# A change to a kernel

A Trainium2 kernel in Tile. Each change is traced through the code before it is run; then its result is given, and at the end why.

## The inputs

From the reference program:

~~~python
D_MODEL = 1024
BATCH = 1
SEQ = 512
DEPTH = 2
CHUNK = 64
N_META = 16
Q_BLOCK = 128
HEAD_DIM = 64
DIFF_WIDTH = D_MODEL // 2
FOX_WIDTH = D_MODEL - DIFF_WIDTH
DIFF_HEADS = DIFF_WIDTH // (2 * HEAD_DIM)
FOX_HEADS = FOX_WIDTH // HEAD_DIM
ROT_DIM = HEAD_DIM // 4
ROPE_THETA = 500000.0
RMS_EPS = 1e-6
SUBLN_EPS = 1e-5
COL_SIZES = (DIFF_WIDTH, DIFF_WIDTH, DIFF_WIDTH, DIFF_WIDTH,
             FOX_WIDTH, FOX_WIDTH, FOX_WIDTH, FOX_HEADS, FOX_WIDTH)
D_IN = 4 * DIFF_WIDTH + 4 * FOX_WIDTH + FOX_HEADS
DEPTH_2 = 1
MEM_LEN = 256
NSA_HEADS = 8
NSA_KV_HEADS = 2
NSA_GROUP = NSA_HEADS // NSA_KV_HEADS
SB_HEADS = 8
MIX_WIDTH = (NSA_HEADS + SB_HEADS) * HEAD_DIM
CMP_LEN = 32
CMP_STRIDE = 16
CMP_HIDDEN = 256
SEL_BLOCK = 64
SEL_TOPK = 16
WINDOW = 512
ROT_DIM_2 = HEAD_DIM // 4
MEM_HEADS = 4
D_FF = 2816
NORM_EPS = 1e-6
NEG = -1e30
FORCE_SCORE = 1e4
KV_W = NSA_KV_HEADS * HEAD_DIM
IN_COLS = sum(IN_SPLITS)
_drawn_inputs = setup_inputs
def setup_inputs(seed=0):
    out = dict(first_inputs(seed))
    for name, value in second_inputs(seed + 1).items():
        if name != "x":
            out[name + "_2"] = value
    return out
def setup_inputs(seed=0):
    import zlib
    import numpy as np
    out = dict(_drawn_inputs(seed))
    spreads = {}
    factors = {'forget_bias': 3.593,
     'subln_gain': 5.716,
     'nsa_q_norm_2': 8.0,
     'nsa_kc_norm_2': 8.0,
     'nsa_ks_norm_2': 8.0,
     'nsa_kw_norm_2': 8.0,
     'cmp_pos_k_2': 8.0,
     'cmp_pos_v_2': 3.254,
     'mem_x_norm_2': 8.0,
     'mem_kv_norm_2': 8.0,
     'mem_q_norm_2': 8.0,
     'mem_k_norm_2': 8.0,
     'ffn2_norm_2': 3.24}
    for name, (base, spread) in spreads.items():
        noise = np.random.default_rng([zlib.crc32(name.encode()), seed]).standard_normal(out[name].shape)
        drawn = base * np.exp(spread * noise) if base else spread * noise
        out[name] = __import__('jax').numpy.asarray(drawn.astype(out[name].dtype))
    for name, factor in factors.items():
        out[name] = (out[name] * factor).astype(out[name].dtype)
    return out
~~~

## The kernel

This version passes the check below. Parts that the changes do not touch are left out, as marked.

~~~python
import heapq
import math
from contextlib import ExitStack
import numpy as np
import concourse.bass as bass
import concourse.tile as tile
from concourse import mybir
from concourse.masks import make_identity
F32 = mybir.dt.float32
F32R = mybir.dt.float32r
BF16 = mybir.dt.bfloat16
I32 = mybir.dt.int32
AF = mybir.ActivationFunctionType
ALU = mybir.AluOpType
AX = mybir.AxisListType
PSUM = bass.MemoryType.PSUM
NEG = -1.0e30
AHEAD = 2
MEM_AB, MEM_STEP, MEM_PRI = 3000.0, 1289.1, 300
SB_FIRST = 1
PT_ACT = (0, 2)
RATIO1 = 2.6
LEFT0 = (9, 9, 9, 0, 0)
LEFT1 = (9, 4, 9, 9, 9)
RL0, RL1, ML0, ML1 = 1.5, 1.5, 2253.99, 2253.99
OPENS = (3, 2)
OPEN_B = 3
CMP_PRI = 300
ATT_PRI = 300
WIDE = (False, True)
EVP = 400
CMP_LAT, MIN_STEP, MIN_STEP2 = 1210.79, 2253.99, 642.83
RAW, W32 = 2, 2
PS_MM, PS_S, PS_T = 3, 2, 2
LAT_EV, LAT_AB, LAT_BC, LAT_RS, LAT_SQ, LAT_HN = 1198.41, 4638.24, 1494.88, 2534.34, 1669.91, 4000.0
RATIO, RATIO_NSA, RATIO_SB = 2.6, 1.3, 1.63
T = 512
NM = 16
TT = T + NM
KD = 8
SEG1 = [(0, 264), (264, 528)]
SEG2 = [(0, 512)]
SEGX = [(16, 528)]
XT = [(NM + 128 * t, 128) for t in range(4)]
FREQS = [1.0, 0.1939227432012558, 0.03760603070259094, 0.007292664609849453,
         0.0014142135623842478, 0.00027424818836152554, 5.3182957344688475e-05,
         1.0313385246263351e-05]
UNITS = [("d", i) for i in range(4)] + [("f", i) for i in range(4)]
COLS = {"dq": 0, "dk": 512, "dv": 1024, "dg": 1536, "fq": 2048, "fk": 2560, "fv": 3072, "fg": 3592}
GA0 = (0, 2, 2, 1, 1, 0, 0, 2)
GA1 = (0, 2, 2, 1, 1, 0, 0, 2)
MEM_AT = (3, 5)
ROUNDS = ((0, 8), (8, 8), (16, 6))
# ... lines 54 to 59 stand in the diff
def shape_constants():
    half = 8
    inv = (1.0 / (np.float32(500000.0) ** (np.arange(0, 16, 2, dtype=np.float32) / np.float32(16)))).astype(np.float32)
    ang = np.arange(TT, dtype=np.float32)[:, None] * inv[None, :]
    rope = np.zeros((128, 2, TT), np.float32)
    rope[:, 0] = 1.0
    for b in (0, 64):
        rope[b:b + half, 0] = np.cos(ang).T
        rope[b + half:b + 2 * half, 0] = np.cos(ang).T
        rope[b:b + half, 1] = -np.sin(ang).T
        rope[b + half:b + 2 * half, 1] = np.sin(ang).T
    i = np.arange(128)[:, None]
    j = np.arange(128)[None, :]
    mask = np.zeros((128, 3, 128), np.float32)
    mask[:, 0][(j // 64) > (i // 64)] = NEG
    mask[:, 1][j > i] = NEG
    mask[:, 2][j >= i] = NEG
    tq = np.arange(T).reshape(4, 128).T
    n = np.arange(32)
    ok = (16 * n + 31)[None, None, :] <= tq[:, :, None]
    ok[:, :, 31] = False
    cmpm = np.zeros((128, 2, 4, 32), np.float32)
    cmpm[:, 0] = ok
    cmpm[:, 1] = np.where(ok, 0.0, NEG)
    sel = np.zeros((128, 8, 128), np.float32)
    for g in range(3):
        for h in range(8):
            sel[32 * g + h, h] = 1.0
    freq = np.broadcast_to(np.asarray(FREQS, np.float32), (128, 8))
    parts = {"rope": rope, "mask": mask, "cmp": cmpm, "sel": sel, "freq": freq}
    return np.ascontiguousarray(np.concatenate([parts[n].reshape(128, -1) for n, _ in CONSTS], axis=1))
def layer_order(l):
    o = []
    gates = [(u + "g", i) for u, i in UNITS]
    for n, (u, i) in enumerate(UNITS):
        o += [(u + x, i) for x in "vkq"]
        for _ in range((GA0, GA1)[l][n]):
            o.append(gates.pop(0))
    return o + [("o", d) for d in range(KD)]
class Stream:
    def __init__(self, net, pool, plan, ahead):
        self.net, self.pool, self.plan, self.ahead = net, pool, plan, ahead
        self.at = 0
        self.ready = {}
        self.used = 0
    def fill(self, n):
        nc = self.net.nc
# ... lines 107 to 118 left out
    def get(self, key, ahead=None):
        self.fill(self.used + 1 + (self.ahead if ahead is None else ahead))
        k, hi, lo = self.ready.pop(self.used)
        assert k == key, (k, key)
        self.used += 1
        return hi, lo
def weight_plan(A):
    plan = []
    def cut(key, src, cols, rows=None):
        r0, r1 = rows or (0, src.shape[0])
        plan.append((key, [src[r0:r1, cols[0]:cols[1]]], (r1 - r0) // 128, cols[1] - cols[0]))
# ... lines 130 to 166 left out
    for half in range(2):
        for c in range(2):
            rows, cols = 128 * half, slice(512 * c, 512 * c + 512)
            plan.append((("mix", "oa", half, c), [wo[r + rows:r + rows + 128, cols] for r in (0, 256)], 2, 512))
# ... lines 171 to 176 left out
class Prep:
    def __init__(self, net, gain, a, b):
        self.net, self.gain, self.a, self.b = net, gain, a, b
        self.X = [None] * KD
        self.ready = False
        self.R = None
    def split(self, d, a=None, b=None):
        net, n = self.net, self.b - self.a
        a, b = a or 0, b or n
        if a == 0:
            self.X[d] = net.parts_of(net.xp, f"x{d}", n)
        net.split(tuple(x[:, a:b] for x in self.X[d]), net.h[d][:, self.a + a:self.a + b], self.gain[:, d:d + 1])
class Net:
    def __init__(self, ctx, tc, A, out):
        self.ctx, self.tc, self.nc, self.A, self.out = ctx, tc, tc.nc, A, out
        self.cp = ctx.enter_context(tc.tile_pool(name="const", bufs=1))
        self.hp = ctx.enter_context(tc.tile_pool(name="resid", bufs=1))
        self.xp = ctx.enter_context(tc.tile_pool(name="xparts", bufs=1))
        self.small = ctx.enter_context(tc.tile_pool(name="small", bufs=6))
# ... lines 196 to 202 left out
    def ps_mm(self):
        return self.psum.tile([128, 512], F32, tag="mm", name="mm", bufs=PS_MM)
    def ps_s(self):
# ... lines 206 to 210 left out
    def at(self, delay, fn):
        self.seq += 1
        heapq.heappush(self.events, (self.clock + delay, self.seq, fn))
# ... lines 214 to 256 left out
    def dense(self, ps, m, W, c0, X, seg, ks=None):
# ... lines 258 to 261 left out
        for k in range(*(ks or (0, nk))):
            xh, xl = X(k)
# ... lines 264 to 268 left out
    def dense_tok(self, ps, Ws, c0, n, X, t0):
        k, nk = 0, sum(W[0].shape[1] for W in Ws)
        for hi, lo in Ws:
            for kk in range(hi.shape[1]):
                xh, xl = (x[:, t0:t0 + 128] for x in X(k))
# ... lines 274 to 279 left out
    def parts(self, key, n=2):
        return [self.ws.get(key + (k,)) for k in range(n)]
    def parts_of(self, pool, tag, n, bufs=1):
        return tuple(pool.tile([128, n], F32R, tag=tag + x, name=tag + x, bufs=bufs) for x in "hl")
    def split(self, dst, src, gain=None):
# ... lines 285 to 289 left out
        else:
            nc.scalar.activation(out=hi, in_=src, func=AF.Copy, scale=gain)
            self.ins.append(nc.vector.scalar_tensor_tensor(out=lo, in0=src, scalar=gain, in1=hi.bitcast(F32),
                                           op0=ALU.mult, op1=ALU.subtract).ins)
        return dst
    def stacks(self, pool, tag, shape, keys, bufs=2):
        S = [pool.tile([128, *shape], F32R, tag=f"{tag}{h}", name=f"{tag}{h}", bufs=bufs) for h in range(2)]
        return S, pool.tile([128, *shape], F32R, tag=tag + "l", name=tag + "l", bufs=bufs) if keys else None
    def stack(self, dst, src, cut):
        nc, v = self.nc, self.nc.vector
        S, L = dst
        for h in range(2):
            own, other = slice(64 * h, 64 * h + 64), slice(64 - 64 * h, 128 - 64 * h)
            hi = cut(S[h])[own]
            nc.scalar.activation(out=hi, in_=src[own], func=AF.Copy)
            if L is not None:
                v.tensor_copy(cut(S[h])[other], src[own])
            v.tensor_tensor(out=cut(S[h])[other] if L is None else cut(L)[own], in0=src[own], in1=hi.bitcast(F32),
                            op=ALU.subtract)
    def qk(self, out, Q, K, h, qc, kc, stop):
        own = slice(64 * h, 64 * h + 64)
        q = Q[0][h]
        self.mm(out, q[(slice(None), *qc)], K[0][h][(slice(None), *kc)], True, False)
        self.mm(out, q[(own, *qc)], K[1][(own, *kc)], False, stop)
    def rsqrt(self, dst, ms, n, p=128):
        v = self.nc.vector
        i = self.small.tile([128, n], I32, tag="rs_i", name="rs_i")
# ... lines 317 to 319 left out
        t, u, z = (self.small.tile([128, n], F32, tag=x, name=x)[:p] for x in ("rs_t", "rs_u", "rs_y"))
# ... lines 321 to 349 left out
    def setup(self):
# ... lines 351 to 371 left out
        with self.tc.tile_pool(name="setup", bufs=1) as sp:
# ... lines 373 to 375 left out
            xs.append(sp.tile([16, 1024], F32, name="xs4"))
# ... lines 377 to 395 left out
            pool = [self.ps_mm, self.ps_s]
            jk = sp.tile([128, 1024], F32, name="jk")
            def square(t):
                n = 128 if t < 4 else 16
                nc.scalar.activation(out=jk[:n], in_=xs[t][:n], func=AF.Square, accum_out=ms[:n, t:t + 1])
# ... lines 401 to 415 left out
            for nm, rows in (("final_gain", 8), ("ffn1_norm_2", 8), ("mix_norm_2", 8),
                             ("mem_x_norm_2", 8), ("mem_kv_norm_2", 8), ("ffn2_norm_2", 8), ("subln_gain", 2)):
                a = A[nm]
# ... lines 419 to 429 left out
            for i, nm in enumerate(("lambda_q1", "lambda_k1", "lambda_q2", "lambda_k2")):
                nc.sync.dma_start(lv[:, i, :], A[nm].rearrange("l d -> (l d)").partition_broadcast(128))
# ... lines 432 to 440 left out
            for nm, s in CONSTS[1:]:
                n = int(np.prod(s))
                cut[nm] = cst[:, o:o + n]
                o += n
            with self.tc.issue_after(self.ins[S_LATE]):
# ... lines 446 to 456 left out
                v.tensor_reduce(out=dots, in_=pr.rearrange("p a (l d) -> p a l d", l=2), axis=AX.X, op=ALU.add)
                nc.scalar.activation(out=dots, in_=dots, func=AF.Exp)
# ... lines 459 to 473 left out
    def norm_feed(self, P, d, a=0, b=None):
# ... lines 475 to 479 left out
        for i in range(1 if P.second is None else 2):
            kw = {} if i == 0 else {"scale": P.second[:, d:d + 1]}
# ... lines 482 to 494 left out
    def norm_end(self, P, token_r=None):
# ... lines 496 to 501 left out
        def sums():
            r = self.small.tile([128, 5], F32, tag="nr", name="nr", bufs=2)
            ms = self.small.tile([128, 5], F32, tag="nm_", name="nm_", bufs=2)
# ... lines 505 to 521 left out
            m2 = self.small.tile([128, 4], F32, tag="nm2_", name="nm2_", bufs=1)
            r2 = self.small.tile([128, 4], F32, tag="nr2", name="nr2", bufs=1)
# ... lines 524 to 539 left out
    def layer(self, l, P, nxt):
# ... lines 541 to 543 left out
        X, R = (lambda k: P.X[k]), P.R
        ws = self.ws
        with ExitStack() as st:
# ... lines 547 to 556 left out
            def evac(t, ps, kind, u, a, b):
# ... lines 558 to 565 left out
                nc.scalar.activation(out=t[:, a:b], in_=ps[:, :n], func=AF.Copy, scale=0.125 if kind == "q" else 1.0)
# ... lines 567 to 571 left out
            def proj(kind, u, i):
                W = ws.get((l, u + kind, i))
# ... lines 574 to 576 left out
                for seg in segs:
                    ps = (self.ps_s if first and kind in PK[l] else self.ps_mm)()
                    self.dense(ps, 128, W, 0, X, seg)
                    pend.append((ps, seg))
# ... lines 581 to 611 left out
            def scores(qT, kT, hh, t, mask, bias, tag, wide=False):
                q0, nq, n = geom(t)
                cuts = [(0, n)] if n <= 512 else [(0, n // 2), (n // 2, n)]
                P_ = ap.tile([128, TT], F32, tag=tag, name=tag, bufs=2)
                nm = self.small.tile([128, 2], F32, tag="nm", name="nm")
                ls = self.small.tile([128, 2], F32, tag="ls", name="ls")
                S = []
                for c, (a, b) in enumerate(cuts):
                    s = (self.ps_mm if wide and (c if len(cuts) == 2 else hh) else self.ps_s)()
                    S.append(s)
                    mms = []
                    w = b - a if nq < 128 else max(b - a, 256)
                    more = bias is not None or (b == n and mask is not None)
                    self.qk(s[:nq, :w], qT, kT, hh, [slice(q0, q0 + nq)], [slice(a, a + w)], not more)
                    if bias is not None:
                        mms.append((bias[:, :nq], self.ck[:, a:b], 0, b - a))
                    if b == n and mask is not None:
                        w = min(128, nq)
                        mms.append((self.identb[:nq, :nq], mask[:nq, :w], b - a - w, w))
                    for x, (lt, rh, o, w) in enumerate(mms):
                        self.mm(s[:nq, o:o + w], lt, rh, False, x == len(mms) - 1)
                    v.tensor_reduce(out=nm[:nq, c:c + 1], in_=s[:nq, :b - a], axis=AX.X, op=ALU.max, negate=True)
                if len(cuts) == 2:
                    v.tensor_tensor(out=nm[:nq, 0:1], in0=nm[:nq, 0:1], in1=nm[:nq, 1:2], op=ALU.min)
                for c, (a, b) in enumerate(cuts):
                    nc.scalar.activation(out=P_[:nq, a:b], in_=S[c][:nq, :b - a], func=AF.Exp, bias=nm[:nq, 0:1],
                                         accum_out=ls[:nq, c:c + 1])
                if len(cuts) == 2:
                    v.tensor_tensor(out=ls[:nq, 0:1], in0=ls[:nq, 0:1], in1=ls[:nq, 1:2], op=ALU.add)
                return P_, ls
# ... lines 642 to 645 left out
            def flip(P_, nq, t, dst):
# ... lines 647 to 650 left out
                for j in range(nb):
                    self.tr(ps[:, 128 * j:128 * j + nq], P_[:nq, NM + 128 * j:NM + 128 * j + 128])
                if nb == 4:
                    psm, o = self.ps_t(), 0
                self.tr(psm[:16, o:o + nq], P_[:nq, 0:NM])
# ... lines 656 to 662 left out
            def diff_unit(i, qT, kT, V, Vm):
                st = {"n": 0}
                On = ap.tile([128, 5, 128], F32, tag="On", name="On", bufs=1)
                ss = self.small.tile([128, 5], F32, tag="ss", name="ss")
                ri = self.small.tile([128, 5], F32, tag="ri", name="ri")
# ... lines 668 to 674 left out
                def a1(t):
# ... lines 676 to 679 left out
                    r1 = self.small.tile([128, 1], F32, tag="r1", name="r1")
                    v.reciprocal(out=r1[:nq], in_=l1[:nq, 0:1])
                    cc = self.small.tile([128, 1], F32, tag="cc", name="cc")
                    v.scalar_tensor_tensor(out=cc[:nq], in0=l0[:nq, 0:1], scalar=r1[:nq],
                                           in1=self.neglam[:nq, l:l + 1], op0=ALU.mult, op1=ALU.mult)
                    v.reciprocal(out=ri[:nq, c:c + 1], in_=l0[:nq, 0:1])
# ... lines 686 to 688 left out
                def b(t, P0):
                    _, nq, n = geom(t)
                    dst = flip_tiles(t)[0]
                    flip(P0, nq, t, dst)
                    self.at(LAT_BC, lambda: pv(t, *dst))
                def pv(t, PT, PTm):
# ... lines 695 to 703 left out
                    nc.scalar.activation(out=On[:nq, c, :], in_=o, func=AF.Copy, scale=ri[:nq, c:c + 1])
                    nc.scalar.activation(out=jk[:nq], in_=On[:nq, c, :], func=AF.Square, accum_out=ss[:nq, c:c + 1])
                    if t < 0:
                        del st["po"]
                    if t == 3:
                        rs = self.small.tile([128, 5], F32, tag="rss", name="rss")
                        v.tensor_scalar(out=ss, in0=ss, scalar1=1.0 / 128, scalar2=1e-5, op0=ALU.mult, op1=ALU.add)
                        self.rsqrt(rs, ss, 5)
                        for c in range(4):
                            nc.scalar.activation(out=On[:, c, :], in_=On[:, c, :], func=AF.Copy, scale=rs[:, c:c + 1])
# ... lines 714 to 717 left out
                def end():
# ... lines 719 to 722 left out
                    nc.scalar.activation(out=Or[:, NM:], in_=ps, func=AF.Copy, scale=self.subln[:, l:l + 1])
                    if not last:
                        ps = self.ps_t()
                        self.tr(ps[:, :16], On[:16, 4, :])
                        nc.scalar.activation(out=Or[:, :NM], in_=ps[:, :16], func=AF.Copy, scale=self.subln[:, l:l + 1])
# ... lines 728 to 731 left out
                for t in tiles:
                    out.append((cost("d", t), lambda t=t: a0(t)))
                    out.append((cost("d", t), lambda t=t: a1(t)))
                return out
            def fox_unit(i, qT, kT, V, Vm):
                st = {}
                Or = ap.tile([128, TT], F32, tag="O", name="Or", bufs=4)
                def a(t, hh):
                    _, nq, n = geom(t)
                    P_, ls = scores(qT, kT, hh, t, self.masks[:, 1], self.sel[:72, 2 * i + hh, :], f"P{hh}",
                                    i == 3 and WIDE[l])
                    rl = self.small.tile([128, 1], F32, tag="rl", name="rl")
                    v.reciprocal(out=rl[:nq], in_=ls[:nq, 0:1])
                    nc.scalar.activation(out=P_[:nq, :n], in_=P_[:nq, :n], func=AF.Copy, scale=rl[:nq])
                    self.at(LAT_AB, lambda: b(t, hh, P_))
                def b(t, hh, P_):
                    _, nq, n = geom(t)
                    if hh == 0:
                        st[t] = flip_tiles(t)
                    flip(P_, nq, t, st[t][hh])
                    if hh == 1:
                        self.at(LAT_BC, lambda: pv(t))
# ... lines 754 to 784 left out
            def gate(u, i):
                W = ws.get((l, u + "g", i))
                d = i + (4 if u == "f" else 0)
                sg = ap.tile([128, TT], F32, tag="G", name="G", bufs=3)
                for a, b in segs_q:
                    n = b - a
                    ps = self.ps_mm()
                    self.dense(ps, 128, W, 0, X, (a, b))
# ... lines 793 to 796 left out
                    nc.scalar.activation(out=th[:, :n], in_=g, func=AF.Tanh, scale=0.5)
# ... lines 798 to 824 left out
            def pump():
                if not state["q"]:
                    if state["next"] < len(UNITS) and UNITS[state["next"]] in units and \
                            (*UNITS[state["next"]], "v") in done and \
                            (UNITS[state["next"]][0] == "d" or done.get("ck")):
# ... lines 830 to 840 left out
            first = True
            gates = [(u, i) for u, i in UNITS]
            for n, (u, i) in enumerate(UNITS):
# ... lines 844 to 846 left out
                if first:
# ... lines 848 to 852 left out
                if first:
                    self.at(0.0, pump)
                    self.forget(l, ap, X, R)
                    done["ck"] = True
                    first = False
# ... lines 858 to 861 left out
            for group in [parts[:n0]] + [[x] for x in parts[n0:]]:
                open_ = []
                for d, s in group:
                    if s is segs_q[0]:
                        W = ws.get((l, "o", d), AHEAD if len(group) == 1 else group[-1][0] - d)
# ... lines 867 to 869 left out
                    open_.append((d, s, (self.ps_mm if len(open_) < 3 else self.ps_s)(), W))
# ... lines 871 to 878 left out
    def forget(self, l, pool, X, R):
# ... lines 880 to 883 left out
        for a, b in SEG1:
            ps = self.ps_mm()
            self.dense(ps, 8, self.ffw[l], 0, X, (a, b))
# ... lines 887 to 889 left out
        nc.scalar.activation(out=e, in_=e, func=AF.Exp, scale=-1.0)
        v.tensor_scalar(out=e, in0=e, scalar1=1.0, scalar2=None, op0=ALU.add)
        nc.scalar.activation(out=y, in_=e, func=AF.Ln)
        nc.scalar.activation(out=z, in_=y, func=AF.Exp, scale=-1.0)
# ... lines 894 to 906 left out
    def ffn(self, f, P, nxt, memory=None):
        nc, v = self.nc, self.nc.vector
        H = [h[:, NM:] for h in self.h]
        with ExitStack() as st:
            ap = st.enter_context(self.tc.tile_pool(name=f + "a", bufs=1))
            mem = self.memory_kv(st) if memory else None
            for r, (m0, n) in enumerate(ROUNDS):
                act = {}
                def up(m):
                    Wg, Wu = self.ws.get((f, "g", m)), self.ws.get((f, "u", m))
                    first = r == 0 and m in FS
                    pg = (self.ps_s if first else self.ps_mm)()
                    self.dense(pg, 128, Wg, 0, lambda k: P.X[k], (0, T))
                    self.wait(lambda: P.ready)
                    R = P.R[:, :T]
# ... lines 922 to 924 left out
                    nc.scalar.activation(out=th, in_=g, func=AF.Tanh, scale=0.5)
                    v.scalar_tensor_tensor(out=g, in0=th, scalar=1.0, in1=g, op0=ALU.add, op1=ALU.mult)
                    pu = (self.ps_s if first else self.ps_mm)()
                    self.dense(pu, 128, Wu, 0, lambda k: P.X[k], (0, T))
# ... lines 929 to 936 left out
                for d in range(KD):
                    W = self.ws.get((f, "d", r, d))
                    ps = self.ps_mm()
# ... lines 940 to 950 left out
    def head_norm(self, pool, x, p, nh, gain, rot):
        v = self.nc.vector
        sq = pool.tile([128, 8, 64], F32, tag="hn_sq", name="hn_sq", bufs=1)
        ss = self.small.tile([128, 8], F32, tag="hn_ss", name="hn_ss")
        rs = self.small.tile([128, 8], F32, tag="hn_rs", name="hn_rs")
        v.tensor_tensor(out=sq[:p, :nh], in0=x, in1=x, op=ALU.mult)
        v.tensor_reduce(out=ss[:p, :nh], in_=sq[:p, :nh], axis=AX.X, op=ALU.add)
# ... lines 958 to 997 left out
    def gain_row(self, pool, names, name, scale=None):
        g = pool.tile([128, len(names), 64], F32, name=name)
        for i, nm in enumerate(names):
            self.nc.sync.dma_start(g[:, i], self.A[nm].rearrange("l d -> (l d)").partition_broadcast(128))
        if scale is not None:
            self.nc.vector.tensor_scalar(out=g, in0=g, scalar1=scale, scalar2=None, op0=ALU.mult)
        return g
    def tables(self):
# ... lines 1006 to 1011 left out
        with self.tc.tile_pool(name="angles", bufs=1) as p:
# ... lines 1013 to 1021 left out
    def memory_kv(self, st):
# ... lines 1023 to 1030 left out
        X = [None] * KD
# ... lines 1032 to 1034 left out
        K = [p.tile([128, 4, 64], F32, name=f"K{t}") for t in range(2)]
        def load(d):
            if d < 2:
                nc.scalar.activation(out=jk, in_=ms[d], func=AF.Square, accum_out=sq[:, d:d + 1])
# ... lines 1039 to 1046 left out
            X[d] = self.split(self.parts_of(p, f"x{d}", 256), mT, self.g_memkv[:, d:d + 1])
# ... lines 1048 to 1050 left out
        def products(x):
            self.wait(lambda: X[KD - 1] is not None)
            Ws = self.parts(("mem", x))
            for t in range(2):
                ps = self.ps_mm()
                self.dense_tok(ps, Ws, 0, 256, lambda k: X[k], 128 * t)
                if x == "v":
                    nc.scalar.activation(out=self.mv[:, t, :], in_=ps[:, :256], func=AF.Copy, scale=r[:, t:t + 1])
                    continue
                nc.scalar.activation(out=K[t].rearrange("p a b -> p (a b)"), in_=ps[:, :256], func=AF.Copy,
                                     scale=r[:, t:t + 1])
                self.head_norm(p, K[t], 128, 4, gk[:, 0:1].to_broadcast([128, 4, 64]), None)
                def flip(t=t):
                    ps = self.ps_t()
                    for i in range(2):
                        self.tr(ps[:, 128 * i:128 * i + 128], K[t][:, 2 * i:2 * i + 2, :].rearrange("p a b -> p (a b)"))
# ... lines 1067 to 1070 left out
    def mixer(self, P, nxt):
# ... lines 1072 to 1074 left out
        X = lambda k: P.X[k]
        with ExitStack() as st:
# ... lines 1077 to 1090 left out
            qp = qst.enter_context(self.tc.tile_pool(name="mq", bufs=1, side="right"))
            cp = cst.enter_context(self.tc.tile_pool(name="cmp", bufs=1, side="right"))
# ... lines 1093 to 1097 left out
            for x in ("kc", "vc"):
                W = self.ws.get(("mix", x))
                ps = self.ps_mm()
                self.dense(ps, 128, W, 0, X, (0, T))
                pend.append((ps, cp.tile([128, T], F32, name=x)))
                if P.ready or x == "vc":
                    self.wait(lambda: P.ready)
                    for ps, c in pend:
                        v.tensor_tensor(out=c, in0=ps, in1=P.R[:, :T], op=ALU.mult)
                        cc.append(c)
# ... lines 1108 to 1123 left out
            for x, n, V in (("sel", 256, vS), ("win", 280, vW)):
                Ws = self.parts(("mix", x), 2 if x == "sel" else 3)
                o = 0 if x == "sel" else 2
                for t in range(4):
                    ps = self.ps_mm()
                    self.dense_tok(ps, Ws, 0, n, X, 128 * t)
                    nc.scalar.activation(out=kk[t][:, o:o + 2].rearrange("p a b -> p (a b)"), in_=ps[:, :128],
                                         func=AF.Copy, scale=rt[:, t:t + 1])
                    nc.scalar.activation(out=V[:, t, :], in_=ps[:, 128:256], func=AF.Copy, scale=rt[:, t:t + 1])
                    if x == "win":
                        nc.scalar.activation(out=gates[:, t, :], in_=ps[:, 256:280], func=AF.Copy,
                                             scale=rt[:, t:t + 1])
# ... lines 1136 to 1139 left out
            nc.scalar.activation(out=gates, in_=gates, func=AF.Exp, scale=-1.0)
            v.tensor_scalar(out=gates, in0=gates, scalar1=1.0, scalar2=None, op0=ALU.add)
            v.reciprocal(out=gates, in_=gates)
            for c in range(2):
                Ws = self.parts(("mix", "q", c))
                for t in range(4):
                    ps = self.ps_mm()
                    self.dense_tok(ps, Ws, 0, 256, X, 128 * t)
                    nc.scalar.activation(out=qs[t].rearrange("p (i a) d -> p i a d", a=2)[:, :, c, :],
                                         in_=ps[:, :256].rearrange("p (i d) -> p i d", i=4), func=AF.Copy,
                                         scale=rt[:, t:t + 1])
# ... lines 1151 to 1155 left out
            rh = self.small.tile([128, 4], F32, tag="rh", name="rh", bufs=1)
            v.tensor_scalar(out=rh, in0=rt, scalar1=0.5, scalar2=None, op0=ALU.mult)
            for c in range(2):
                Ws = self.parts(("sb", "v", c))
                for t in range(4):
                    ps = self.ps_mm()
                    self.dense_tok(ps, Ws, 0, 256, X, 128 * t)
                    nc.scalar.activation(out=vB[:, t, 256 * c:256 * c + 256], in_=ps[:, :256], func=AF.Copy,
                                         scale=rh[:, t:t + 1])
            sT = [qp.tile([128, T], F32, tag="qs", name="sT", bufs=4) for _ in range(2)]
            def cmp_products():
                for a in range(2):
                    ps = self.ps_s()
# ... lines 1169 to 1171 left out
            def cmp_scores(t):
                P_ = qp.tile([128, 8, 32], F32, tag="Pc", name="Pc", bufs=3)
                m, l = (self.small.tile([128, 8], F32, tag=x, name=x) for x in ("cm", "cl"))
# ... lines 1175 to 1179 left out
                v.tensor_tensor(out=P_, in0=ps[:, :256].rearrange("p (h n) -> p h n", h=8), in1=bc(self.cmpm[:, 1, t], 8),
                                op=ALU.add)
                v.tensor_reduce(out=m, in_=P_, axis=AX.X, op=ALU.max)
                v.tensor_tensor(out=P_, in0=P_, in1=bh(m), op=ALU.subtract)
                nc.scalar.activation(out=P_, in_=P_, func=AF.Exp)
                v.tensor_tensor(out=P_, in0=P_, in1=bc(self.cmpm[:, 0, t], 8), op=ALU.mult)
                v.tensor_reduce(out=l, in_=P_, axis=AX.X, op=ALU.add)
                v.tensor_scalar(out=l, in0=l, scalar1=1e-30, scalar2=None, op0=ALU.max)
                v.reciprocal(out=l, in_=l)
                gv = gates[:, t, :].rearrange("p (h b) -> p h b", b=3)
                v.tensor_tensor(out=l, in0=l, in1=gv[:, :, 0], op=ALU.mult)
                v.tensor_tensor(out=P_, in0=P_, in1=bh(l), op=ALU.mult)
                def cmp_flip():
                    ps = self.ps_t()
                    for a in range(2):
                        self.tr(ps[:, 128 * a:128 * a + 128], P_[:, 4 * a:4 * a + 4, :].rearrange("p a b -> p (a b)"))
# ... lines 1196 to 1200 left out
            sp = st.enter_context(self.tc.tile_pool(name="msb", bufs=1))
# ... lines 1202 to 1211 left out
            fp = st.enter_context(self.tc.tile_pool(name="mf", bufs=1))
            def sb_proj(i):
                for x in "kq":
                    W = self.ws.get(("sb", x, i))
                    ps = self.ps_mm()
                    self.dense(ps, 128, W, 0, X, (0, T))
# ... lines 1218 to 1224 left out
            def flip(P_, n, eng):
# ... lines 1226 to 1228 left out
                for j in range(nb):
                    self.tr(ps[:, 128 * j:128 * j + 128], P_[:, 128 * j:128 * j + 128])
# ... lines 1231 to 1243 left out
            def nsa_steps(i):
                st_ = {}
                def a(t, hf):
                    n = 128 * (t + 1)
                    hh = i + 4 * hf
                    w = max(n, 256)
                    nm, l = (self.small.tile([128, 2], F32, tag=x, name=x) for x in ("nm2", "l2"))
                    P_ = fp.tile([128, 2, T], F32, tag="P2", name="P2", bufs=3)
                    for b in range(2):
                        s = self.ps_s()
                        self.qk(s[:, :w], qT, kT, hf, [i, slice(128 * t, 128 * t + 128)], [b, slice(0, w)], False)
                        self.mm(s[:, n - 128:n], self.identb, self.masks[:, 1], False, True)
                        v.tensor_reduce(out=nm[:, b:b + 1], in_=s[:, :n], axis=AX.X, op=ALU.max, negate=True)
                        nc.scalar.activation(out=P_[:, b, :n], in_=s[:, :n], func=AF.Exp, bias=nm[:, b:b + 1],
                                             accum_out=l[:, b:b + 1])
                    v.reciprocal(out=l, in_=l)
                    v.tensor_tensor(out=l, in0=l, in1=gates[:, t, 3 * hh + 1:3 * hh + 3], op=ALU.mult)
                    for b in range(2):
                        if b:
                            nc.scalar.activation(out=P_[:, b, :n], in_=P_[:, b, :n], func=AF.Copy, scale=l[:, b:b + 1])
                        else:
                            v.tensor_scalar(out=P_[:, b, :n], in0=P_[:, b, :n], scalar1=l[:, b:b + 1], scalar2=None,
                                            op0=ALU.mult)
                        self.soon(LAT_AB + 900 * b, ATT_PRI, lambda b=b: fl(t, hf, b, P_, n))
                def fl(t, hf, b, P_, n):
                    if ("c", 3) not in done and (i or t):
                        self.soon(300.0, ATT_PRI, lambda: fl(t, hf, b, P_, n))
                        return
                    st_[t, hf, b] = flip(P_[:, b], n, b)
                    if hf == 1 and b == 1:
                        self.soon(LAT_BC, ATT_PRI, lambda: pv(t))
                def pv(t):
# ... lines 1276 to 1278 left out
                    qc = slice(128 * t, 128 * t + 128)
                    if "po" not in st_:
                        st_["po"] = self.ps_o()
                    po = st_["po"]
                    for b, V in enumerate((vS, vW)):
                        for j in range(t + 1):
                            for hf in range(2):
                                self.mm(po[64 * hf:64 * hf + 64, qc], V[:, j, 64 * hf:64 * hf + 64],
                                        st_[t, hf, b][:, j, :], b == 0 and j == 0, False)
# ... lines 1288 to 1293 left out
            def sb_steps(p):
                st_ = {}
                def a(t, hf):
                    n = 128 * (t + 1)
                    qc = slice(128 * t, 128 * t + 128)
                    rows = slice(64 * hf, 64 * hf + 64)
                    s = self.ps_s()
                    self.mm(s[:, :n], qS[p][rows, qc], kS[p][rows, :n], True, False)
                    self.mm(s[:, n - 128:n], self.identb, self.masks[:, 2], False, True)
                    P_ = fp.tile([128, 2, T], F32, tag="P2", name="P2", bufs=3)
                    th, c = P_[:, 0], P_[:, 1]
                    nc.scalar.activation(out=th[:, :n], in_=s[:, :n], func=AF.Tanh, scale=0.5)
                    sc = done["tp"].tile([128, T + 1], F32, tag="sc", name="sc", bufs=2)
                    v.memset(sc[:, n:n + 1], 1.0)
                    nc.scalar.activation(out=c[:, :n], in_=th[:, :n], func=AF.Copy, scale=-0.5, bias=0.5)
                    v.tensor_tensor_scan(out=sc[:, 0:n][:, ::-1], data0=c[:, :n][:, ::-1], data1=self.ones.to_broadcast([128, n]),
                                         initial=1.0, op0=ALU.mult, op1=ALU.mult)
                    v.scalar_tensor_tensor(out=th[:, :n], in0=th[:, :n], scalar=1.0, in1=sc[:, 1:n + 1],
                                           op0=ALU.add, op1=ALU.mult)
                    self.soon(LAT_AB + 500, ATT_PRI, lambda: fl(t, hf, th, n))
                def fl(t, hf, th, n):
                    st_[t, hf] = flip(th, n, 1)
                    if hf == 1:
                        self.soon(LAT_BC, ATT_PRI, lambda: pv(t))
                def pv(t):
                    qc = slice(128 * t, 128 * t + 128)
                    if "po" not in st_:
                        st_["po"] = self.ps_o()
                    po = st_["po"]
                    for j in range(t + 1):
                        for hf in range(2):
                            self.mm(po[64 * hf:64 * hf + 64, qc], vB[:, j, 128 * p + 64 * hf:128 * p + 64 * hf + 64],
                                    st_[t, hf][:, j, :], j == 0, j == t)
                    if t == 2 and p == 3:
                        st_["cat"] = cat_parts(done["tp"], f"ca{p}", po, 0, 384)
                    if t == 3:
                        catB[p] = cat_parts(done["tp"], f"ca{p}", po, 384 if p == 3 else 0, T, st_.get("cat"))
# ... lines 1331 to 1362 left out
            def get_from(cat, half):
                def get(k):
                    self.wait(lambda: 2 * half + k in cat)
                    return cat[2 * half + k]
                return get
            for half in range(2):
                for d in range(KD):
                    if d % 4 == 0:
                        W = self.ws.get(("mix", "oa", half, d // 4))
                    ps = self.ps_mm()
                    self.dense(ps, 128, W, 128 * (d % 4), get_from(catA, half), (0, T))
                    v.tensor_tensor(out=H[d], in0=ps, in1=H[d], op=ALU.add)
            for group in [range(OPEN_B)] + [[d] for d in range(OPEN_B, KD)]:
                open_ = []
                for d in group:
                    if d % 2 == 0:
                        W = self.ws.get(("mix", "ob", d // 2), 1 if d < OPEN_B else None)
                    open_.append((d, self.ps_mm(), W))
# ... lines 1381 to 1387 left out
    def compress(self, cp, qp, cc, kcT, vcr, gc, rotc, done):
# ... lines 1389 to 1401 left out
        for i in range(2):
            KX = cp.tile([128, 2, 8, 2, 32], F32, tag="KX", name="KX", bufs=2)
            KXs.append(KX)
# ... lines 1405 to 1424 left out
        def hidden(c):
            if c == 0:
                acc.append(self.ps_s())
# ... lines 1428 to 1443 left out
            nc.scalar.activation(out=y, in_=y, func=AF.Tanh, scale=math.sqrt(2.0 / math.pi))
# ... lines 1445 to 1476 left out
                    v.tensor_copy(kcT[64 * r:64 * r + 64, hh], ps[64 * hh:64 * hh + 64, :32])
            done["kc"] = True
        return hidden
    def memory_operands(self):
        nc, v = self.nc, self.nc.vector
        self.mst = ExitStack()
        p = self.mst.enter_context(self.tc.tile_pool(name="mo", bufs=1, side="right"))
        w, hi, lo = (p.tile([128, KD, 256], t, name=x) for x, t in (("mw", F32), ("mwh", F32R), ("mwl", F32R)))
        for k in range(2):
            part = slice(4 * k, 4 * k + 4)
            nc.sync.dma_start(w[:, part], self.A["mem_wq_2"][0, 512 * k:512 * k + 512].rearrange("(k p) c -> p k c", p=128))
            nc.scalar.activation(out=hi[:, part], in_=w[:, part], func=AF.Copy)
            v.tensor_tensor(out=lo[:, part], in0=w[:, part], in1=hi[:, part].bitcast(F32), op=ALU.subtract)
        self.mW = (hi, lo)
        self.mK = self.stacks(p, "mk", [2, 256], True, 1)
        self.stack(self.mK, self.mkT, lambda x: x)
    def memory(self, P, nxt):
        nc, v = self.nc, self.nc.vector
        H = [h[:, NM:] for h in self.h]
        X = lambda k: P.X[k]
        with ExitStack() as st:
            ap = st.enter_context(self.tc.tile_pool(name="ca", bufs=1))
            K = self.mK
            if SQB:
                nxt.squares = (ap, SQB)
            Q = self.stacks(ap, "mq", [2, T], False, 1)
            rq = ap.tile([128, 2, 4, 2], F32, name="rq")
            pair = ap.tile([128, 2], F32, name="pair")
            ch, cl = (ap.tile([128, 2, T], F32R, name=x) for x in ("mh", "ml"))
            done = {}
            st_ = {}
            v.memset(pair, 0.0)
            for h in range(2):
                v.memset(pair[64 * h:64 * h + 64, h:h + 1], 1.0)
            def first(fn):
                def f():
                    with self.tc.high_priority(offset=MEM_PRI):
                        fn()
                return f
            def squares(i, sq):
                ss = self.ps_t()
                for t in range(4):
                    self.mm(ss[:, 2 * t:2 * t + 2], sq[:, 128 * t:128 * t + 128], pair, True, True)
                self.wait(lambda: P.ready)
                ms = self.small.tile([128, 4, 2], F32, tag="mms", name="mms", bufs=2)
                v.scalar_tensor_tensor(out=ms, in0=ss[:, :8].rearrange("p (t a) -> p t a", t=4), scalar=1.0 / 64,
                                       in1=P.eps.unsqueeze(2).to_broadcast([128, 4, 2]),
                                       op0=ALU.mult, op1=ALU.add)
                self.rsqrt(rq[:, i].rearrange("p t h -> p (t h)"), ms.rearrange("p t a -> p (t a)"), 8)
                done["r", i] = True
# ... lines 1527 to 1542 stand in the diff
                    v.tensor_scalar(out=P_[:, h], in0=P_[:, h], scalar1=l[:, h:h + 1], scalar2=None, op0=ALU.mult)
                self.at(MEM_AB, first(lambda: b(t, i, P_)))
            def b(t, i, P_):
                ps = self.ps_t()
                for h in range(2):
                    for j in range(2):
                        self.tr(ps[:, 256 * h + 128 * j:256 * h + 128 * j + 128], P_[:, h, 128 * j:128 * j + 128])
                PT = ap.tile([128, 2, 2, 128], F32, tag="PTc", name="PTc", bufs=4)
                (nc.scalar.copy if i else v.tensor_copy)(PT.rearrange("p a b c -> p (a b c)"), ps)
                self.at(LAT_BC, first(lambda: pv(t, i, PT)))
            def pv(t, i, PT):
                qc = slice(128 * t, 128 * t + 128)
                ps = self.ps_o()
                for j in range(2):
                    for h in range(2):
                        self.mm(ps[64 * h:64 * h + 64, :128],
                                self.mv[:, j, 128 * i + 64 * h:128 * i + 64 * h + 64], PT[:, h, j], j == 0, j == 1)
                nc.scalar.copy(ch[:, i, qc], ps[:, :128])
                v.tensor_tensor(out=cl[:, i, qc], in0=ps[:, :128], in1=ch[:, i, qc].bitcast(F32), op=ALU.subtract)
                done[t, i] = True
            for i in range(2):
                ps = self.ps_mm()
                self.dense(ps, 128, self.mW, 128 * i, X, (0, T))
                sq = ap.tile([128, T], F32, tag="msq", name="msq", bufs=2)
                nc.scalar.activation(out=sq, in_=ps, func=AF.Square)
                self.stack((Q[0], None), ps, lambda x: x[:, i])
                self.at(LAT_EV, first(lambda i=i, sq=sq: squares(i, sq)))
            todo = [(t + u, i) for t in (0, 2) for i in range(2) for u in range(2)]
            def pump():
                if ("r", todo[0][1]) not in done:
                    self.at(200.0, first(pump))
                    return
                a(*todo.pop(0))
                if todo:
                    self.at(MEM_STEP, first(pump))
            self.at(LAT_EV, first(pump))
            Ws = [self.ws.get(("mem", "o", 0)), self.ws.get(("mem", "o", 1), 0)]
            def get(c, last):
                def f(k):
                    self.wait(lambda: all((t, k) in done for t in range(2 * c, 2 * c + 2)))
                    return ch[:, k], cl[:, k]
                return f
            for c in range(2):
                for d in range(KD):
                    W = Ws[d // 4]
                    ps = self.ps_mm()
                    seg = (256 * c, 256 * c + 256)
                    self.dense(ps, 128, W, 128 * (d % 4), get(c, d == KD - 1), seg)
                    hd = H[d][:, seg[0]:seg[1]]
                    v.tensor_tensor(out=hd, in0=ps[:, :256], in1=hd, op=ALU.add)
                    self.norm_feed(nxt, d, *seg)
            self.norm_end(nxt)
        self.mst.close()
    def store(self, d):
        nc = self.nc
        def flip():
            ps = self.ps_t()
            for t in range(4):
                self.tr(ps[:, 128 * t:128 * t + 128], self.h[d][:, NM + 128 * t:NM + 128 * t + 128])
            o = self.tp.tile([128, 4, 128], F32, tag="o", name="o", bufs=2)
            nc.scalar.copy(o.rearrange("p a b -> p (a b)"), ps)
            nc.sync.dma_start(self.out[0, :, 128 * d:128 * d + 128].rearrange("(t p) c -> p t c", p=128), o)
        self.at(LAT_EV, flip)
    def run(self):
        P = self.setup()
        P1 = self.norm_begin(self.g_l[1], 0, TT)
        self.layer(0, P, P1)
        gg = self.cp.tile([128, 8], F32, name="gg")
        self.nc.vector.tensor_tensor(out=gg, in0=self.g_final, in1=self.g_ffn1, op=ALU.mult)
        P2 = self.norm_begin(gg, NM, TT, self.g_final)
        self.layer(1, P1, P2)
        self.bp.release()
        self.tables()
        P3 = self.norm_begin(self.g_mix, NM, TT)
        P3.token_r = self.rt[:, 0]
        self.ffn("ffn1", P2, P3, True)
        P4 = self.norm_begin(self.g_memx, NM, TT)
        P4.spread = False
# ... lines 1621 to 1645 left out
~~~

## The check

Each version is built for the chip and then run in the instruction-level simulator with its race detector on. The run must end, and the outputs must be finite and agree with the reference within bounds. A version can fail by a data race, a semaphore race, a deadlock, NaN or inf, wrong values, a read of memory that it has not written, or a refusal by the build. The simulator fills memory that was never written with NaN and refuses most reads of bytes that still belong to an earlier tile. Tile gives a tile its slot at its first write; tiles of one tag take their slots in the order in which the code first writes them, while other ready work may be reordered; a deadlock over slots is found when the kernel is built.

## Change 1, to the kernel above

~~~diff
--- before.py
+++ after.py
@@ -54,6 +54,7 @@
 S_LATE = 12
 SQB = 0
 FS = (0,)
+MEM_MM = (3, 4)
 PK = ("v", "v")
 CONSTS = (("rope", (2, TT)), ("mask", (3, 128)), ("cmp", (2, 4, 32)), ("sel", (8, 128)), ("freq", (8,)))
 ROPE = 2 * TT
@@ -1527,16 +1528,15 @@
             def a(t, i):
                 nm, l = (self.small.tile([128, 2], F32, tag=x, name=x) for x in ("nm2", "l2"))
                 P_ = ap.tile([128, 2, 256], F32, tag="Pm", name="Pm", bufs=4)
-                S = []
                 st_["n"] = st_.get("n", 0) + 1
+                s = (self.ps_mm if st_["n"] in MEM_MM else self.ps_s)()
                 for h in range(2):
-                    s = (self.ps_s if st_["n"] % 2 else self.ps_mm)()
-                    S.append(s)
-                    self.qk(s[:, :256], Q, K, h, [i, slice(128 * t, 128 * t + 128)], [i, slice(0, 256)], True)
-                    v.tensor_reduce(out=nm[:, h:h + 1], in_=s[:, :256], axis=AX.X, op=ALU.max, negate=True)
+                    self.qk(s[:, 256 * h:256 * h + 256], Q, K, h, [i, slice(128 * t, 128 * t + 128)],
+                            [i, slice(0, 256)], True)
+                v.tensor_reduce(out=nm, in_=s.rearrange("p (h k) -> p h k", h=2), axis=AX.X, op=ALU.max, negate=True)
                 v.tensor_tensor(out=nm, in0=nm, in1=rq[:, i, t], op=ALU.mult)
                 for h in range(2):
-                    nc.scalar.activation(out=P_[:, h], in_=S[h][:, :256], func=AF.Exp, bias=nm[:, h:h + 1],
+                    nc.scalar.activation(out=P_[:, h], in_=s[:, 256 * h:256 * h + 256], func=AF.Exp, bias=nm[:, h:h + 1],
                                          scale=rq[:, i, t, h:h + 1], accum_out=l[:, h:h + 1])
                 v.reciprocal(out=l, in_=l)
                 for h in range(2):
~~~

### Trace

1. The diff, hunk by hunk.
- Hunk 1 adds `MEM_MM = (3, 4)`, which is read only in `a(t, i)` of `memory`.
- Hunk 2 replaces two PSUM tiles per call with one `[128, 512]` tile `s`. Its tag is "mm" on calls 3 and 4, and it comes from `ps_s` otherwise. Head h writes columns 256h to 256h+256. One `tensor_reduce` replaces two, and the `Exp` reads column halves of `s`. The list `S` goes.

2. Shape of `s`. `ps_mm` returns `[128, 512]` F32, which is 2 KiB per partition, one bank. The body of `ps_s` is left out, but `sb_steps` writes `s[:, :n]` with n = 512 at t = 3, so the tile has at least 512 columns. Slices 0:256 and 256:512 fit, and each matmul output stays inside the bank.

3. Does head 1's start flag spoil head 0? `qk` issues `self.mm(out, ..., True, False)` and then `self.mm(out, ..., False, stop)`. The Trainium skill (PSUM — Partial Sum Buffer) states that a first matmul clears the written-bits of the whole bank on the quadrants it writes, but not the data, and that matmuls start and complete in program order. It warns that two groups open at once in one bank and quadrant cannot both use the flag. In written order:
- h=0 start clears the bits and writes columns 0:256.
- h=0 second adds where the bits are set.
- h=1 start clears the bits, leaves the data of 0:256 in place and writes 256:512.
- h=1 second adds on 256:512.

Nothing accumulates onto 0:256 afterwards, so both sums are complete and the groups never overlap.

4. Could h=1's start fall between h=0's two matmuls? All four now target the single tile `s` and one bank, and they are written group after group. They read the same tags of operands, `Q[0][h]`, `K[0][h]` and `K[1]`. `self.stack((Q[0], None), ps, lambda x: x[:, i])` writes both heads for index i, and `memory_operands` writes K. The body of `self.mm` is left out, so the printed lines give no ground for an interleave. A wrong interleave would drop the first product of head 0.

5. Row tiles. The second matmul of `qk` uses `own` rows: 0:64 for h=0 and 64:128 for h=1. Both now write the same bank, and the same page warns of two row tiles of one tiling mode writing one bank and quadrant at the same time. The sequence is full 128 rows (h=0), rows 0:64, full 128 rows (h=1), rows 64:128. The two half-row matmuls are not neighbours. Between them stands a 128-row matmul that occupies every row group, and the rows 64:128 matmul accumulates onto that matmul's own output columns. The full matmul separates the pair.

6. The reduce. `s.rearrange("p (h k) -> p h k", h=2)` gives `[128, 2, 256]`. `AX.X` folds the innermost axis into `nm` of `[128, 2]`, so `nm[:, h]` is minus the maximum of columns 256h to 256h+256, the same value as before. It has one PSUM input on VectorE, which is legal. All 512 columns are written by `qk` before the read. A `ps_s` tile wider than 512 would break this, but its users write at most 512 columns. The next vector instruction, `nm * rq[:, i, t]`, reads `nm` through a dependency that Tile tracks.

7. Bank collisions between engines. The reduce depends on both heads' matmuls. Each `Exp` takes `bias=nm[:, h:h + 1]`, which follows the reduce and the multiply, so ScalarE reads the bank only after TensorE and VectorE have finished with it. The two `Exp` instructions share one engine. Head h reads the half that head h wrote, with unchanged scale and `accum_out`.

8. Slots, run by hand. `todo` is (0,0), (1,0), (0,1), (1,1), (2,0), (3,0), (2,1), (3,1), and `ps_s` has `PS_S` = 2 slots.
- Calls 1 and 2 take the two `ps_s` slots.
- Calls 3 and 4 take "mm".
- Call 5 reuses a `ps_s` slot after the `Exp` of an earlier call, which is already written.
- Call 8 does the same.

Each release depends only on instructions inside its own call.

9. Deadlock on "mm" (`PS_MM` = 3)? In the final loop `ps = self.ps_mm()` precedes `dense`, and `get` waits for `done` for k=0, (0,0) and (1,0), and then for k=1, (0,1) and (1,1). The tile is first written at k=0. Calls 3 and 4 are exactly (0,1) and (1,1), so in the worst case the open output tile holds one slot while these calls take two: three of three. Both call tiles free after their own `Exp`, which needs no output tile. The two projection tiles free after `Square` and `stack`. Earlier, even calls took two "mm" tiles each, so the demand falls from eight tiles to two. No cycle forms.

10. Removed work and space. `S` has no remaining reader in the printed hunk, no waits were written by hand, and no tag or buffer count grows.

11. Weighing. No fault is certain on the printed lines. The riskiest new access is head 1's pair of matmuls into the bank holding head 0's scores. It is closed by `qk` finishing each group with `False, stop` before the next starts with a full-row `True, False`. A residual risk of a row-tile conflict or reordering remains. The forecast is a pass.

Verdict before the run: it passes the check (chance of passing: 80 in 100).

### Result

The version failed with a data race.

~~~text
PsumBankConflict: PSUM bank conflict (core 0): PE WRITE(s_15931) and the earlier PE WRITE(s_15931) both use PSUM bank 6, partitions 0-31, and nothing orders them: the earlier instruction is PE instruction #8781 and engine PE is only synchronized with PE instructions through #8776. PSUM collision: two Tensor Engine matmuls from different row tiles (stationary operands at SBUF partitions 0 and 64, tiling mode 64x128) write the same PSUM bank quadrant (partitions 0-127 and 0-127) without ordering. The PE array runs different row tiles of one tiling mode concurrently; on trn2 this is NRT error 1004 (PSUM_COLLISION) at 4 or more fp32 columns per matmul and silently wrong sums at 1-2 columns.
Prior Instruction I-15933 :  PE Matmult out=[dt.float32@s_15931_set:[[512, 128], [1, 256]]] in=[dt.float32r@mkl_14958_set:[[512, 64], [1, 256]], dt.float32r@mq0_15794_set:[[1024, 64], [1, 128]]] start_tensor_calc=False stop_tensor_calc=True tile_size=(64, 128) tile_position=(0, 0) 
Current Instruction I-15935 :  PE Matmult out=[dt.float32@s_15931_set+256:[[512, 128], [1, 256]]] in=[dt.float32r@mkl_14958_set+32768:[[512, 64], [1, 256]], dt.float32r@mq1_15795_set+65536:[[1024, 64], [1, 128]]] start_tensor_calc=False stop_tensor_calc=True tile_size=(64, 128) tile_position=(64, 0)  update:S[PE_49]+=13
~~~

## Trying a fix

The message names two TensorE writes of `s_15931` in bank 6: I-15933, head 0's correction with 64 rows from partition 0, and I-15935, head 1's with 64 rows from partition 64. Both are the second `self.mm` of `qk`, restricted to `own`. Change 1 gave both heads one `s`, so these row tiles now share a bank. Step 5 raised this pair but wrongly let the full-row matmul between them order it; PE is synchronized only through #8776, before #8781. A repair can remove one row tile or supply a wait. A reduce per head would supply it, but undo the merged reduce. Giving head 1 a full-row correction, with zeros in rows 0:64, keeps it. `w` is unused after its split and can hold that operand. No other printed use of `qk` puts both heads in one tile.

~~~diff
--- before.py
+++ after.py
@@ -1492,4 +1492,7 @@
         self.mK = self.stacks(p, "mk", [2, 256], True, 1)
         self.stack(self.mK, self.mkT, lambda x: x)
+        self.mkz = w[:, 0:2].bitcast(F32R)
+        v.tensor_scalar(out=self.mkz[:64], in0=self.mkT[:64], scalar1=0.0, scalar2=None, op0=ALU.mult)
+        v.tensor_copy(self.mkz[64:], self.mK[1][64:].bitcast(F32))
     def memory(self, P, nxt):
         nc, v = self.nc, self.nc.vector
@@ -1532,6 +1535,8 @@
                 s = (self.ps_mm if st_["n"] in MEM_MM else self.ps_s)()
                 for h in range(2):
-                    self.qk(s[:, 256 * h:256 * h + 256], Q, K, h, [i, slice(128 * t, 128 * t + 128)],
-                            [i, slice(0, 256)], True)
+                    sh, q = s[:, 256 * h:256 * h + 256], Q[0][h][:, i, 128 * t:128 * t + 128]
+                    own = slice(0, 128 if h else 64)
+                    self.mm(sh, q, K[0][h][:, i], True, False)
+                    self.mm(sh, q[own], (self.mkz if h else K[1])[own, i], False, True)
                 v.tensor_reduce(out=nm, in_=s.rearrange("p (h k) -> p h k", h=2), axis=AX.X, op=ALU.max, negate=True)
                 v.tensor_tensor(out=nm, in0=nm, in1=rq[:, i, t], op=ALU.mult)
~~~

Only head 0 now uses a 64-row tile, and the other three matmuls span all rows. `nsa_steps` already follows a half-row matmul with a full-row one in one bank. Zeros cancel head 1's low query rows, so its sum is unchanged. `mkz` is a view of `w`, so no space is added, and Tile orders its writes after the split's reads. The left-out body of `self.mm`, or writing through a bitcast view, could still object. A pass is likely. Chance of passing: 84 in 100.

The patched version was refused by the build.

~~~text
DOES NOT COMPILE: [INTERNAL_ERROR] [NCC_INLA001] Unhandled exception with message: === BIR verification failed ===
Reason: Instruction output is consumed by FP32r matmult I-15937 but is not rounded to FP32r
Instruction: I-14950
Opcode: DMACopy
Instruction Source: (DMACopy: I-14950)Source Kernel "kernel:"File "kernel.py",line 1488
Output index: 0
Argument AP:
Access Pattern: [[2048,128],[256,4],[1,256]]
Offset: 0
Memory Location: {mw_14947}@SB<0,198624>(128x8192)#Internal DebugInfo: <mw_14947||[128, 8, 256]>
[cut]
~~~

### A second try, on top of the first

The run shows that the first try's patch fell short: the build refused it before the race check, so its cause is untested. The message, cut at its end, says that FP32r matmult I-15937 consumes an output not rounded to FP32r, that of DMACopy I-14950. Its location is `mw_14947`, the tile `w` that `nc.sync.dma_start` fills in `memory_operands`. The view `mkz` is rewritten with F32R values, but the DMA's bytes in the same location still count as an input of the matmult. The operand needs a home with rounded writers only. `self.mW[0]` is F32R, written by `activation`, and the printed lines use it last in the two projections of `memory`. Writing there after them, before `pump` is queued, costs no space; both inputs come from `self.mK[1]`.

~~~diff
--- before.py
+++ after.py
@@ -1492,7 +1492,4 @@
         self.mK = self.stacks(p, "mk", [2, 256], True, 1)
         self.stack(self.mK, self.mkT, lambda x: x)
-        self.mkz = w[:, 0:2].bitcast(F32R)
-        v.tensor_scalar(out=self.mkz[:64], in0=self.mkT[:64], scalar1=0.0, scalar2=None, op0=ALU.mult)
-        v.tensor_copy(self.mkz[64:], self.mK[1][64:].bitcast(F32))
     def memory(self, P, nxt):
         nc, v = self.nc, self.nc.vector
@@ -1538,5 +1535,5 @@
                     own = slice(0, 128 if h else 64)
                     self.mm(sh, q, K[0][h][:, i], True, False)
-                    self.mm(sh, q[own], (self.mkz if h else K[1])[own, i], False, True)
+                    self.mm(sh, q[own], (Kz if h else K[1])[own, i], False, True)
                 v.tensor_reduce(out=nm, in_=s.rearrange("p (h k) -> p h k", h=2), axis=AX.X, op=ALU.max, negate=True)
                 v.tensor_tensor(out=nm, in0=nm, in1=rq[:, i, t], op=ALU.mult)
@@ -1573,4 +1570,7 @@
                 self.stack((Q[0], None), ps, lambda x: x[:, i])
                 self.at(LAT_EV, first(lambda i=i, sq=sq: squares(i, sq)))
+            Kz = self.mW[0][:, 0:2]
+            v.tensor_scalar(out=Kz[:64], in0=K[1][:64].bitcast(F32), scalar1=0.0, scalar2=None, op0=ALU.mult)
+            v.tensor_copy(Kz[64:], K[1][64:].bitcast(F32))
             todo = [(t + u, i) for t in (0, 2) for i in range(2) for u in range(2)]
             def pump():
~~~

Every writer of `Kz` is now a compute instruction with an F32R output, as in `stack`, so the refusal should go. Only head 0 keeps a 64-row tile, which removes the racing pair. Tile holds the two writes until the projections have read `mW`, and `a` is called only later. No tile is added. The remaining risk is a left-out later use of `mW`, or a further race that the refusal hid. A pass is likely. Chance of passing: 86 in 100.

The patched version passed the check.

The pass confirms both cures: the refusal is gone, and no further row-tile pair raises an error. It does not prove the patch on a chip, where it was not run. The merged reduce and the single bank per call stay. Given up are the whole of blocks 0 and 1 of `self.mW[0]` after the projections, and head 1's half-row correction. Head 1's correction also waits for two vector writes.

## Why change 1 failed

The deciding rule is that different row tiles of one tiling mode may not write one bank and quadrant at once, and that software must synchronize them. The Trainium skill (PSUM — Partial Sum Buffer) gives it, with an error at four or more columns. Before the change each head had its own `s`, hence its own bank. Whether the intervening matmul separates them on a chip was not run. The refusal's rule, for a DMA from a kernel input such as I-14950: what it writes to an operand of an FP32r matmul must be rounded to FP32r.

The trace in hindsight. Step 5 found the right pair and the right rule, then closed the suspicion with "The full matmul separates the pair." It assumed that a 128-row matmul issued between two half-row matmuls acts as synchronization. The rule asks for software synchronization between row tiles, and queue position is not a wait. The `own` slice in `qk` and the single `s` above `for h in range(2)` showed before the run that both row tiles shared a bank. The patched version keeps that `s` and widens head 1's correction instead.

Step 11 repeated the error. It named this access as the riskiest and closed it with "`qk` finishing each group with `False, stop`", a flag that orders nothing; it did keep a residual risk of a row-tile conflict. Step 3 answered only the question of the written-bits and is sound on that. The counts in steps 8 and 9 hold: eight calls, with "mm" demand falling from eight tiles to two.

To carry over. When two PSUM tiles are merged into column halves of one bank, list the start partition and row count of the operands of every matmul that writes the bank. Matmuls from different row tiles of one tiling mode that write the same bank and quadrant need a real wait or an explicit drain between them; otherwise, for example, give them separate banks, or widen one of them to all rows with zeros. The check does not count an intervening matmul as a wait.
